# A change to a kernel

A Trainium2 kernel in raw Bass for eight cores. Each change is traced through the code before it is run; then its result is given, and at the end why.

## The inputs

From the reference program:

~~~python
D_MODEL = 1024
BATCH = 8
SEQ = 4096
DEPTH = 1
GRID_W = 64
CTX_LEN = 256
FOURIER_WIDTH = D_MODEL // 2
FOURIER_GROUPS = 4
FOURIER_GROUP_DIM = FOURIER_WIDTH // FOURIER_GROUPS
LRU_WIDTH = D_MODEL
LRU_HEADS = 8
LRU_HEAD_DIM = LRU_WIDTH // LRU_HEADS
LRU_CONV_W = 4
LRU_C = 8.0
N_DIR = 2
D_FF = 2816
N_MOD = 6
RMS_EPS = 1e-6
IN_WIDTH = FOURIER_WIDTH + 2 * LRU_WIDTH + 2 * D_MODEL
def setup_inputs(seed: int = 0) -> dict:
    key = jax.random.key(seed)
    ks = jax.random.split(key, 24)
    f32 = jnp.float32
    L, D, R, F = DEPTH, D_MODEL, LRU_WIDTH, FOURIER_WIDTH
    def nrm(k, shape, scale):
        return jax.random.normal(k, shape, f32) * scale
    a_target = jax.random.uniform(ks[12], (L, N_DIR, R), f32, 0.9, 0.999)
    sig = a_target ** (1.0 / LRU_C)
    lru_lambda = jnp.log(sig) - jnp.log1p(-sig)
    return {
        "x": nrm(ks[0], (BATCH, SEQ, D), 1.0),
        "c": nrm(ks[1], (BATCH, D), 1.0),
        "ctx": nrm(ks[2], (BATCH, CTX_LEN, D), 1.0),
        "c_ctx": nrm(ks[3], (D,), 1.0),
        "mod_w": nrm(ks[4], (L, D, N_MOD * D), 0.5 * D ** -0.5),
        "mod_b": nrm(ks[5], (L, N_MOD * D), 0.02),
        "norm1_g": 1.0 + nrm(ks[6], (L, D), 0.02),
        "norm2_g": 1.0 + nrm(ks[7], (L, D), 0.02),
        "w_in": nrm(ks[8], (L, D, IN_WIDTH), D ** -0.5),
        "lru_conv_w": nrm(ks[9], (L, LRU_CONV_W, R), LRU_CONV_W ** -0.5),
        "lru_conv_b": nrm(ks[10], (L, R), 0.02),
        "lru_ga_w": nrm(ks[11], (L, N_DIR, LRU_HEADS, LRU_HEAD_DIM, LRU_HEAD_DIM), LRU_HEAD_DIM ** -0.5),
        "lru_ga_b": nrm(ks[13], (L, N_DIR, R), 0.02),
        "lru_gx_w": nrm(ks[14], (L, N_DIR, LRU_HEADS, LRU_HEAD_DIM, LRU_HEAD_DIM), LRU_HEAD_DIM ** -0.5),
        "lru_gx_b": nrm(ks[15], (L, N_DIR, R), 0.02),
        "lru_lambda": lru_lambda,
        "w_fourier": nrm(ks[16], (L, F, D), F ** -0.5),
        "w_lru_out": nrm(ks[17], (L, R, D), R ** -0.5),
        "w_o": nrm(ks[18], (L, D, D), D ** -0.5),
        "ffn_w_up": nrm(ks[19], (L, D, 2 * D_FF), D ** -0.5),
        "ffn_conv_w": nrm(ks[20], (L, 3, 3, 2 * D_FF), 1.0 / 3.0),
        "ffn_conv_b": nrm(ks[21], (L, 2 * D_FF), 0.02),
        "ffn_w_down": nrm(ks[22], (L, D_FF, D), D_FF ** -0.5),
        "final_g": 1.0 + nrm(ks[23], (D,), 0.02),
    }
~~~

## The kernel

This version passes the check below. Parts that the changes do not touch are left out, as marked.

~~~python
import itertools
import numpy as np
import ml_dtypes
import concourse.bass as bass
import concourse.mybir as mybir
from concourse.bass_utils import run_bass_kernel_spmd
AF = mybir.ActivationFunctionType
ALU = mybir.AluOpType
F32 = mybir.dt.float32
BF16 = mybir.dt.bfloat16
SB_BASE = 16640
SB_END = 229344
# ... lines 13 to 23 left out
    def wait_ge(self, sem, v):
        if v > 0 and self.passed.get(sem, 0) < v:
            self.passed[sem] = v
            self.e.wait_ge(SEM[sem], v + BASE.get(sem, 0))
# ... lines 28 to 30 left out
def inc(name, n=1):
    COUNT[name] += n
    return SEM[name], n
def build_program():
    nc = bass.Bass("TRN2", target_bir_lowering=False)
    def din(name, shape, dt=F32):
        return nc.dram_tensor(name, list(shape), dt, kind="ExternalInput").ap()
    x_d = din("x", [NTOK, D])
    ctx_d = din("ctx", [NCTX, D])
    cvec_d = din("cvec", [128, 8, 2])
    modw_d = din("mod_w", [D, 6 * D])
    modb_d = din("mod_b", [128, 48])
    n1g_d = din("n1g", [128, 8])
    n2g_d = din("n2g", [128, 8])
    fg_d = din("final_g", [1, D])
    win_d = din("w_in", [D, 4608])
    lcw_d = din("lcw", [128, 8, 4])
    lcb_d = din("lcb", [128, 8])
    ga_d = din("ga", [128, 2048])
    gx_d = din("gx", [128, 2048])
    gab_d = din("gab", [128, 2, 8])
    gxb_d = din("gxb", [128, 2, 8])
    lam_d = din("lam", [128, 2, 8])
    wf_d = din("w_f", [512, D])
    wr_d = din("w_r", [D, D])
    wo_d = din("w_o", [D, D])
    wu_d = din("w_up", [D, 2 * DFF])
    fcq_d = din("fcq", [128, 44, 64])
    fbq_d = din("fbq", [128, 44, 4])
    i32_d = din("i32", [128, 32], BF16)
    wd_d = din("w_down", [DFF, D])
    idf_d = din("identf", [128, 128])
    idb_d = din("identb", [128, 128], BF16)
    cc_d = din("cc", [128, 384], BF16)
    fk_d = din("fk", [128, 128], BF16)
    ft_d = din("ft", [128, 17, 512], BF16)
    out_d = nc.dram_tensor("out", [NTOK, D], F32, kind="ExternalOutput").ap()
    row_s = nc.dram_tensor("row_s", [2, D], F32, kind="Internal").ap()
    wf_s = nc.dram_tensor("wf_s", [4, 128, 1024], BF16, kind="Internal").ap()
    wr_s = nc.dram_tensor("wr_s", [4, 128, 2048], BF16, kind="Internal").ap()
    wo_s = nc.dram_tensor("wo_s", [4, 128, 2048], BF16, kind="Internal").ap()
    wu_s = nc.dram_tensor("wu_s", [22, 128, 2048], BF16, kind="Internal").ap()
    wd_s = nc.dram_tensor("wd_s", [2, 128, 22, 512], BF16, kind="Internal").ap()
    zf_s = nc.dram_tensor("zf_s", [NTOK, 512], BF16, kind="Internal").ap()
# ... lines 75 to 81 stand in the diff
    class Alloc:
        def __init__(self, off):
            self.off = off
        def __call__(self, name, shape, dtype):
            n = 2 if dtype == BF16 else 4
            for d in shape[1:]:
                n *= d
            off, self.off = self.off, self.off + (n + 63) // 64 * 64
            assert self.off <= SB_END, (name, self.off)
            return nc.alloc_sbuf_tensor_at(name, list(shape), dtype, offset=off)
    sb = Alloc(SB_BASE)
    identf = sb("identf", [128, 128], F32)
    identb = sb("identb", [128, 128], BF16)
    cc = sb("cc", [128, 384], BF16)
    modc = sb("modc", [128, 48, 2], F32)
    S1 = sb("S1", [128, 2, 8], F32)
    B1 = sb("B1", [128, 2, 8], F32)
    S2 = sb("S2", [128, 8], F32)
    B2 = sb("B2", [128, 8], F32)
    n1g = sb("n1g", [128, 8], F32)
    n2g = sb("n2g", [128, 8], F32)
    lcw = sb("lcw", [128, 8, 4], F32)
    lcb = sb("lcb", [128, 8], F32)
    gab = sb("gab", [128, 2, 8], F32)
    gxb = sb("gxb", [128, 2, 8], F32)
    cneg = sb("cneg", [128, 2, 8], F32)
    cnegh = sb("cnegh", [128, 2, 8], F32)
    H0 = sb("H0", [128, 2, 8], F32)
    FBQ = sb("FBQ", [128, 44, 4], F32)
    I32 = sb("I32", [128, 32], BF16)
    small = sb("small", [128, 64], F32)
    CV = sb("CV", [128, 8, 2], F32)
    SCB = sb("SCB", [128, 8, 2], BF16)
    MODB = sb("MODB", [128, 48], F32)
    GC = sb("GC", [128, 2, 8], F32)
    EPS_AP = sb("EPS_AP", [128, 1], F32)
# ... lines 118 to 126 left out
    DYN = (sb.off + 63) // 64 * 64
    HB = [Alloc(DYN + 8192 * i)(f"HB{i}", [128, 8, 512], BF16) for i in range(NB)]
    R_OFF = DYN + 65536
    al = Alloc(R_OFF)
    ZXH = al("ZXH", [128, 4100], BF16)
    late_off = al.off
    WLF = [al("WLF0", [128, 8, 128], BF16)]
    WLR = [al("WLR0", [128, 8, 128], BF16)]
    kU_off = al.off
    WLF.append(al("WLF1", [128, 8, 128], BF16))
    WLR.append(al("WLR1", [128, 8, 128], BF16))
    WLX = al("WLX", [128, 8, 128], BF16)
    WLY = al("WLY", [128, 8, 128], BF16)
    lru_off = al.off
    LU = al("LU", [128, 4096], F32)
    LUB = al("LUB", [128, 4096], BF16)
    LSET = [(al(f"LR{i}", [128, 1024], F32), al(f"LI{i}", [128, 1024], F32), al(f"LA{i}", [128, 1024], F32)) for i in range(2)]
    LDG = al("LDG", [128, 2, 4, 128], BF16)
    LCAR = al("LCAR", [128, 16], F32)
    GTL = al("GTL", [128, 4096], BF16)
    GR = [al(f"GR{i}", [128, 512], F32) for i in range(4)]
    y_off = al.off
    LH1 = al("LH1", [128, 4096], F32)
    LHB = al("LHB", [128, 1024], F32)
    LSET.append((al("LR2", [128, 1024], F32), al("LI2", [128, 1024], F32), al("LA2", [128, 1024], F32)))
    Y = Alloc(y_off)("Y", [128, 4, 4096], BF16)
    SEM.clear()
    BASE.clear()
    COUNT.clear()
    free = []
    def need(names, soft=False):
        for n in names.split():
            handle, total = free.pop() if free and not soft else (nc.alloc_semaphore(name=n), 0)
            SEM[n], BASE[n], COUNT[n] = handle, total, total
    def over(names):
# ... lines 162 to 168 stand in the diff
        with nc.Block() as block:
            if pe:
                @block.tensor
                def _(e):
                    pe(Q(e, passed["pe"]))
            if act:
                @block.scalar
                def _(e):
                    act(Q(e, passed["act"]))
            if dve:
                @block.vector
                def _(e):
                    dve(Q(e, passed["dve"]))
            if pool:
                @block.gpsimd
                def _(e):
                    pool(Q(e, passed["pool"]))
            if sp:
                @block.sync
                def _(e):
                    sp(Q(e, passed["sp"]))
    def act_norm_stats(q, i, xt, junk):
        e, sc = q.e, small[:, (2 * i) % 64:(2 * i) % 64 + 2]
        e.activation(out=junk[:], in_=xt, func=AF.Square, accum_out=sc[:, 0:1]).then_inc(*inc("n_sum"))
        q.wait_ge("n_sum", i + 1)
        e.activation(out=sc[:, 1:2], in_=sc[:, 0:1], func=AF.Sqrt, bias=EPS_AP[:, 0:1], scale=1.0 / D).then_inc(*inc("n_rms"))
    def dve_norm_scale(q, i, xt, xs):
        e, sc = q.e, small[:, (2 * i) % 64:(2 * i) % 64 + 2]
        q.wait_ge("n_rms", i + 1)
        e.reciprocal(out=sc[:, 1:2], in_=sc[:, 1:2]).then_inc(*inc("n_rcp"))
        q.wait_ge("n_rcp", i + 1)
        q.wait_ge("n_tr", 2 * (i - 1))
        e.tensor_scalar(out=xs[i % 2][:], in0=xt, scalar1=sc[:, 1:2], scalar2=None, op0=ALU.mult).then_inc(*inc("n_xs"))
    def pe_norm_transpose(q, i, xs, banks, evicted):
        e = q.e
        q.wait_ge("n_xs", i + 1)
        for half in range(2):
# ... lines 206 to 210 left out
    def act_norm_evict(q, i, scol, bcol, dst, bank):
        q.wait_ge("n_tr", 2 * i + 1)
        for kc in range(4):
            ins = q.e.activation(out=dst(kc), in_=ps[bank][:, kc * 128:(kc + 1) * 128], func=AF.Identity,
                                 bias=bcol[:, kc:kc + 1], scale=scol[:, kc:kc + 1])
        ins.then_inc(*inc("n_eva"))
    def dve_norm_evict(q, i, scol, bcol, dst, bank):
        q.wait_ge("n_tr", 2 * i + 2)
        for kc in range(4, 8):
            ins = q.e.tensor_scalar(out=dst(kc), in0=ps[bank][:, (kc - 4) * 128:(kc - 3) * 128], scalar1=scol[:, kc:kc + 1],
                                    scalar2=bcol[:, kc:kc + 1], op0=ALU.mult, op1=ALU.add)
        ins.then_inc(*inc("n_evd"))
    need("modin silu modmm modcp lamt")
# ... lines 224 to 230 left out
    al = Alloc(lru_off)
# ... lines 232 to 236 left out
    al = Alloc(lru_off + 52480 + 4096)
# ... lines 238 to 242 left out
    def sp_mod(q):
# ... lines 244 to 246 left out
        for dst, src in ((identf, idf_d), (identb, idb_d), (cc, cc_d), (n1g, n1g_d), (n2g, n2g_d), (lcw, lcw_d), (lcb, lcb_d),
                         (gab, gab_d), (gxb, gxb_d), (cneg, lam_d), (I32, i32_d), (FBQ, fbq_d)):
            e.dma_start(out=dst[:], in_=src).then_inc(*inc("consts", 16))
# ... lines 250 to 259 left out
    def act_mod(q):
# ... lines 261 to 264 left out
        e.activation(out=cneg[:], in_=cneg[:], func=AF.Exp, scale=-1.0).then_inc(*inc("lamt"))
        q.wait_ge("lamt", 1)
        e.activation(out=cneg[:], in_=cneg[:], func=AF.Ln, bias=1.0).then_inc(*inc("lamt"))
# ... lines 268 to 295 left out
    need("n_sum n_rms n_rcp n_xs n_tr n_eva n_evd a_zfmm a_zfd a_zxmm a_zx zxc0 c_mm c_ev c_u c_ub c_gmm c_tanh c_exp c_sq c_b c_bu c_h c_h0")
# ... lines 297 to 426 left out
        e.tensor_copy(out=kUB[:], in_=kU[:]).then_inc(*inc("c_ub"))
    stage(pe_a, act_a, dve_a, pool_a, sp_a)
    over("n_sum n_rms n_rcp n_xs n_tr n_eva n_evd ctx xa0 xa1 a_zfmm a_zfd a_zxmm a_zx zxc0 c_mm c_ev")
    need("f_in0 f_in1 f_in2 f_in3 f_z0 f_z1 f_z2 f_z3 f_fk f_ft z1_st0 z1_st1 z1_st2 f_s1 f_e1 f_mm f_pq f_cc f_yd f_ya")
    al = Alloc(lru_off)
# ... lines 432 to 444 left out
    al = Alloc(lru_off)
# ... lines 446 to 450 left out
    Y_V = [Y[:, g, :].rearrange("p (k r) -> p r k", r=32) for g in range(4)]
# ... lines 452 to 533 left out
    def act_f(q):
        e = q.e
        for d in range(2):
            q.wait_ge("c_h0", d)
            for h in range(8):
                b_r, b_i, cs_ = context_gate(h)
                q.wait_ge("c_gmm", 2 * d + h // 4 + 1)
                e.activation(out=kR[:, h, :], in_=ps[b_r][:, cs_], func=AF.Tanh, bias=gab[:, d, h:h + 1], scale=0.5).then_inc(*inc("c_tanh"))
                e.activation(out=kI[:, h, :], in_=ps[b_i][:, cs_], func=AF.Tanh, bias=gxb[:, d, h:h + 1], scale=0.5).then_inc(*inc("c_tanh"))
            q.wait_ge("c_tanh", 16 * (d + 1))
            for h in range(8):
                e.activation(out=context_decay(d, h), in_=kR[:, h, :], func=AF.Exp, bias=cnegh[:, d, h:h + 1], scale=cnegh[:, d, h:h + 1]).then_inc(*inc("c_exp"))
            q.wait_ge("c_exp", 16 * d + 8)
            for h in range(8):
                e.activation(out=kR[:, h, :], in_=kR[:, h, :], func=AF.Exp, bias=cneg[:, d, h:h + 1], scale=cneg[:, d, h:h + 1]).then_inc(*inc("c_exp"))
            q.wait_ge("c_exp", 16 * d + 16)
            e.activation(out=kR[:], in_=kR[:], func=AF.Sqrt, bias=QUARTER[:, 0:1], scale=-0.25).then_inc(*inc("c_sq"))
        def mirror(ev):
# ... lines 552 to 556 left out
            dst = Y_V[g][:, 32 - k1 - k + 1:32 - k1 + 1, :][:, ::-1, ::-1]
            e.activation(out=dst, in_=src, func=AF.Copy, scale=YSCALE).then_inc(*inc("f_ya"))
# ... lines 559 to 566 left out
    def dve_f(q):
# ... lines 568 to 593 left out
        for ev in range(NEV):
# ... lines 595 to 599 left out
            dst = Y_V[g][:, k1:units[u][-1] + 1:16 if u == 0 else 1, :]
            e.tensor_scalar(out=dst, in0=src, scalar1=YSCALE, scalar2=None, op0=ALU.mult).then_inc(*inc("f_yd"))
# ... lines 602 to 614 left out
    need("y_st row_st l_gc gst0 gst1 gst2 gst3 rst0 rst1 rst2 rst3 "
# ... lines 616 to 635 left out
        for kind in kinds.split():
# ... lines 637 to 651 left out
        for kind, head, k, u in unit_list[w]:
# ... lines 653 to 711 left out
        for unit in unit_list[-1]:
# ... lines 713 to 725 left out
    def act_l(q):
        e = q.e
        def tanh_step(n):
            g = n // 2
            h, di, d, oi, hf = segment(g)
            r_, i_, a_ = LSET[g % 3]
# ... lines 732 to 737 left out
            e.activation(out=r_[:, ts_], in_=ps[b][:], func=AF.Tanh, bias=gab[:, d, h:h + 1], scale=0.5).then_inc(*inc("l_tanh"))
            q.wait_ge("l_gmm", 2 * n + 2)
            e.activation(out=i_[:, ts_], in_=ps[b + 1][:], func=AF.Tanh, bias=gxb[:, d, h:h + 1], scale=0.5).then_inc(*inc("l_tanh"))
        def decay(g):
            h, di, d, oi, hf = segment(g)
            r_, i_, a_ = LSET[g % 3]
            q.wait_ge("l_tanh", 4 * g + 4)
            e.activation(out=a_[:], in_=r_[:], func=AF.Exp, bias=cnegh[:, d, h:h + 1], scale=cnegh[:, d, h:h + 1]).then_inc(*inc("l_exp"))
        def root(g):
            r_ = LSET[g % 3][0]
            q.wait_ge("l_aa", g + 1)
            e.activation(out=r_[:], in_=r_[:], func=AF.Sqrt, bias=QUARTER[:, 0:1], scale=-0.25).then_inc(*inc("l_sq"))
        def gate(kind, head, k, u):
# ... lines 751 to 753 left out
            e.activation(out=GR[n % 4][:], in_=ps[4 + u % 4][:], func=AF.Tanh, scale=0.5).then_inc(*inc("l_eva"))
# ... lines 755 to 782 left out
    def dve_l(q):
# ... lines 784 to 806 left out
        def square(g):
            r_, i_, a_ = LSET[g % 3]
            q.wait_ge("l_exp", g + 1)
            e.tensor_tensor(out=r_[:], in0=a_[:], in1=a_[:], op=ALU.mult).then_inc(*inc("l_aa"))
        def drive(g):
            h, di, d, oi, hf = segment(g)
            r_, i_, a_ = LSET[g % 3]
            q.wait_ge("l_sq", g + 1)
            e.scalar_tensor_tensor(out=i_[:], in0=i_[:], scalar=1.0, in1=r_[:], op0=ALU.add, op1=ALU.mult).then_inc(*inc("l_b"))
# ... lines 816 to 818 left out
            e.tensor_tensor(out=i_[:], in0=i_[:], in1=LU[:, hf * TH:(hf + 1) * TH], op=ALU.mult).then_inc(*inc("l_bu"))
        def scan(g):
            h, di, d, oi, hf = segment(g)
            r_, i_, a_ = LSET[g % 3]
# ... lines 823 to 841 left out
            if d == 0:
                ins = e.tensor_tensor_scan(out=out, data0=a_[:], data1=i_[:], initial=init, op0=ALU.mult, op1=ALU.add)
            else:
                ins = e.tensor_tensor_scan(out=out[:, ::-1], data0=a_[:, ::-1], data1=i_[:, ::-1], initial=init, op0=ALU.mult, op1=ALU.add)
# ... lines 846 to 856 left out
        for unit in unit_list[-1]:
# ... lines 858 to 973 left out
                    evicted(q, kind, head, k)
                    e.dma_start(out=gate_s[k, head][:, 0 if kind == "gf" else 1, :], in_=GR[n % 4][:]).then_inc(*inc(f"gst{n % 4}", 16))
            if p == 0 and h > 0:
                result(h - 1, 2)
                result(h - 1, 3)
            if w == 30:
                q.wait_ge("l_gc", 2)
                for i in range(2):
                    e.dma_start(out=row_s[i].rearrange("(j p) -> p j", p=128), in_=GC[:, i, :], allow_slow_non_contiguous=True).then_inc(*inc("row_st", 16))
            if p == 3:
                result(h, 0)
                result(h, 1)
        result(7, 2)
        result(7, 3)
        for i in range(4):
            q.wait_ge(f"gst{i}", 16 * 32)
            q.wait_ge(f"rst{i}", 16 * 8)
        q.wait_ge("row_st", 32)
    stage(pe_l, act_l, dve_l, pool_l, sp_l)
    over("y_st row_st l_gc gst0 gst1 gst2 gst3 rst0 rst1 rst2 rst3 "
         "l_dg l_unit l_eva l_evd l_ub l_gmm l_tanh l_exp l_aa l_sq l_b l_bu l_h l_car l_hs l_ro")
    need("rows_in wf_in wr_in0 wr_in1 wr_in2 wr_in3 wo_in yb0 yb1 rb0 rb1 gg0 gg1 gg2 gg3 xq0 xq1 xq2 xq3 xq4 xq5 "
         "b_mm b_gt b_mg b_omm b_og b_x1 b_sum b_rms b_rcp b_xs b_tr b_ev")
    al = Alloc(DYN)
    H2 = al("H2", [128, 8, 2112], BF16)
    h2_end = al.off
    WF = al("WF", [128, 4, 4, 256], BF16)
    WR = al("WR", [128, 4, 8, 256], BF16)
    WO = al("WO", [128, 8, 1024], BF16)
    YB = [al(f"YB{i}", [128, 4, 512], BF16) for i in range(2)]
    RB = [al(f"RB{i}", [128, 8, 512], BF16) for i in range(2)]
    GG = [al(f"GG{i}", [128, 2, 512], F32) for i in range(4)]
    XQ = [al(f"XQ{i}", [128, D], F32) for i in range(6)]
    MG = [Alloc(ga_off)("MG0", [128, 8, 512], BF16), al("MG1", [128, 8, 512], BF16)]
    GT = [al(f"GT{i}", [128, 512], F32) for i in range(2)]
# ... lines 1009 to 1015 stand in the diff
    def b_scratch(n):
        return small[:, (2 * n) % 64:(2 * n) % 64 + 2]
    def sp_b(q):
        e = q.e
        def rows_y(blk):
            if blk >= 2:
                q.wait_ge("b_mm", 16 * (blk - 1))
            e.dma_start(out=YB[blk % 2][:], in_=y_s[blk]).then_inc(*inc(f"yb{blk % 2}", 16))
        def rows_r(blk):
            if blk >= 2:
                q.wait_ge("b_mm", 16 * (blk - 1))
            e.dma_start(out=RB[blk % 2][:], in_=r_s.rearrange("h p (b c) -> b p h c", c=512)[blk]).then_inc(*inc(f"rb{blk % 2}", 16))
        def gates(t):
            if t >= 4:
                q.wait_ge("b_mg", t - 3)
            e.dma_start(out=GG[t % 4][:], in_=gate_s[t // 8, t % 8]).then_inc(*inc(f"gg{t % 4}", 16))
        def tokens(n):
            if n >= 6:
                q.wait_ge(f"x1st{n % 6}", 64 * (n // 6))
                q.wait_ge("b_xs", n - 5)
            e.dma_start(out=XQ[n % 6][:], in_=x_q[n]).then_inc(*inc(f"xq{n % 6}", 16))
        q.wait_ge("cv_w3", 192)
        rows_y(0)
        gates(0)
        rows_r(0)
        for t in range(1, 4):
            gates(t)
        for dst, src in ((G1ROW, row_s[0:1]), (G2ROW, row_s[1:2]), (FGROW, fg_d)):
            e.dma_start(out=dst[:], in_=src.broadcast_to([128, D])).then_inc(*inc("rows_in", 16))
        e.dma_start(out=WO[:].rearrange("p (m f) c -> p m (f c)", m=4), in_=wo_s.rearrange("m p f -> p m f")).then_inc(*inc("wo_in", 16))
        for t in range(NSTEP):
            if t + 4 < NSTEP:
                gates(t + 4)
            if t % 8 == 2 and t // 8 + 1 < NB:
                rows_y(t // 8 + 1)
# ... lines 1051 to 1053 left out
    def pe_b(q):
        e = q.e
        q.wait_ge("wf_in", 16)
        for t in range(NSTEP + 10):
# ... lines 1058 to 1074 left out
                ob, j, hc = o // 8, (o % 8) // 2, o % 2
                q.wait_ge("wo_in", 16)
                q.wait_ge("b_mg", 8 * ob + 8)
                q.wait_ge("b_og", o - 1)
                for kc in range(8):
                    ins = e.matmul(ps[4 + hc][:], lhsT=MG[ob % 2][:, kc, j * 128:(j + 1) * 128], rhs=WO[:, kc, hc * 512:(hc + 1) * 512],
                                   start=kc == 0, stop=kc == 7)
                ins.then_inc(*inc("b_omm"))
            if t >= 11 and t % 2 == 1:
                n = (t - 11) // 2
                q.wait_ge("b_xs", n + 1)
                for half in range(2):
                    q.wait_ge("b_ev", 2 * (n - 1) + half + 1)
                    for c in range(4):
                        kc = half * 4 + c
                        ins = e.transpose(ps[6 + half][:, c * 128:(c + 1) * 128], XSB[n % 2][:, kc * 128:(kc + 1) * 128], identf[:])
                    ins.then_inc(*inc("b_tr"))
    def act_b(q):
        e = q.e
        def stats(n):
            sc = b_scratch(n)
            q.wait_ge("b_x1", 2 * n + 2)
            e.activation(out=JUNKB[:], in_=XQ[n % 6][:], func=AF.Square, accum_out=sc[:, 0:1]).then_inc(*inc("b_sum"))
            q.wait_ge("b_sum", n + 1)
            e.activation(out=sc[:, 1:2], in_=sc[:, 0:1], func=AF.Sqrt, bias=EPS_AP[:, 0:1], scale=1.0 / D).then_inc(*inc("b_rms"))
        def rows(n):
            for half in range(2):
                q.wait_ge("b_tr", 2 * n + half + 1)
                if n >= 24 and half == 0:
                    q.wait_ge(f"hst{n // 4 % 2}", 64)
                for c in range(4):
                    kc = half * 4 + c
                    src = ps[6 + half][:, c * 128:(c + 1) * 128]
                    pairs = src.rearrange("p (r j c) -> p r c j", r=2, c=2)
                    sc, bc = S2[:, kc:kc + 1], B2[:, kc:kc + 1]
                    if n < 16:
# ... lines 1111 to 1118 stand in the diff
                ins.then_inc(*inc("b_ev"))
        e.dma_start(out=WF[:].rearrange("p m kc c -> p m (kc c)"), in_=wf_s.rearrange("m p f -> p m f")).then_inc(*inc("wf_in", 16))
        for m in range(4):
            e.dma_start(out=WR[:, m].rearrange("p kc c -> p (kc c)"), in_=wr_s[m]).then_inc(*inc(f"wr_in{m}", 16))
        for n in range(32):
            stats(n)
            if n > 0:
                rows(n - 1)
        rows(31)
    def dve_b(q):
        e = q.e
        for t in range(NSTEP + 10):
            blk, m = t // 8, t % 8
            if t < NSTEP:
                gg = GG[t % 4]
                q.wait_ge(f"gg{t % 4}", 16 * (t // 4 + 1))
                for x in range(2):
                    q.wait_ge("b_mm", 2 * t + x + 1)
                    e.scalar_tensor_tensor(out=gg[:, x, :], in0=gg[:, x, :], scalar=1.0, in1=ps[2 * (t % 2) + x][:], op0=ALU.add,
                                           op1=ALU.mult).then_inc(*inc("b_gt"))
                q.wait_ge("b_gt", 2 * t + 2)
                if blk >= 2:
                    q.wait_ge("b_omm", 8 * (blk - 1))
                e.tensor_tensor(out=MG[blk % 2][:, m, :], in0=gg[:, 0, :], in1=gg[:, 1, :], op=ALU.add).then_inc(*inc("b_mg"))
            if 8 <= t < NSTEP + 8:
                o = t - 8
                n, hc = o // 2, o % 2
                hs = slice(hc * 512, (hc + 1) * 512)
                q.wait_ge("rows_in", 48)
                q.wait_ge("b_omm", o + 1)
                q.wait_ge("b_x1", o - 1)
                e.tensor_tensor(out=GT[hc][:], in0=ps[4 + hc][:], in1=G1ROW[:, hs], op=ALU.mult).then_inc(*inc("b_og"))
                q.wait_ge(f"xq{n % 6}", 16 * (n // 6 + 1))
                q.wait_ge("b_og", o + 1)
                e.tensor_tensor(out=XQ[n % 6][:, hs], in0=XQ[n % 6][:, hs], in1=GT[hc][:], op=ALU.add).then_inc(*inc("b_x1"))
            if t >= 10 and t % 2 == 0:
                n = (t - 10) // 2
                sc = b_scratch(n)
                q.wait_ge("b_rms", n + 1)
                e.reciprocal(out=sc[:, 1:2], in_=sc[:, 1:2]).then_inc(*inc("b_rcp"))
                q.wait_ge("b_rcp", n + 1)
                q.wait_ge("b_tr", 2 * (n - 1))
                e.tensor_scalar(out=XSB[n % 2][:], in0=XQ[n % 6][:], scalar1=sc[:, 1:2], scalar2=None, op0=ALU.mult).then_inc(*inc("b_xs"))
    def pool_b(q):
        e = q.e
        def store(n):
            q.wait_ge("b_x1", 2 * n + 2)
            for rp in range(2):
                for cp in range(2):
                    e.dma_start(out=x1_q[n, rp, cp], in_=XQ[n % 6][64 * rp + cp:64 * rp + 64:2, :]).then_inc(*inc(f"x1st{n % 6}", 64 // 4))
        def later_rows(blk):
            q.wait_ge("b_ev", 2 * (4 * blk + 4))
            for p in range(4):
                c0 = 512 * p + 128 * (blk - 4)
# ... lines 1173 to 1181 stand in the diff
        for i in range(6):
# ... lines 1183 to 1195 stand in the diff
    al = Alloc(h2_end)
    FCQ = al("FCQ", [128, 44, 64], BF16)
    PB = al("PB", [128, 22, 2048], BF16)
    U = al("U", [128, 2, 4, PL], BF16)
    RG = [al(f"rgn{i}", [128, 2048], BF16) for i in range(RGP)]
    WUP = [t[:].rearrange("p (kc c) -> p kc c", c=256) for t in RG]
    dn_off = al.off
    UT = [al(f"UT{i}", [128, 2, 4, PL], BF16) for i in range(2)]
    P = [al(f"P{i}", [128, 4, 512], BF16) for i in range(2)]
    GTG = [al(f"GTG{i}", [128, 512], F32) for i in range(2)]
    dn_end = al.off
    al = Alloc(dn_off)
    XR = [al(f"XR{i}", [128, D], F32) for i in range(5)]
    JUNKN = al("JUNKN", [128, D], BF16)
    DT = [al(f"DT{i}", [128, 512], F32) for i in range(2)]
    WDH = [al("wdh0", [128, 4, 512], BF16)]
    al = Alloc(g_off)
    WDH += [al(f"wdh{i}", [128, 4, 512], BF16) for i in range(1, 4)]
    WDP = [t[:].rearrange("p (kc c) -> p kc c", c=512) for t in RG] + WDH
    SOUT = small
    def x1_rows(half, n):
        q_, iq = n // 4, n % 4
        return q_ * 1024 + (16 * half + 4 * iq) * 32
# ... lines 1219 to 1226 stand in the diff
                q.wait_ge("u_act", use // 2 + 1)
            else:
                q.wait_ge("u_dve", (use + 1) // 2)
    def u_evict(q, s, k, copy):
        half = s // 22
        use = u_use(s, k)
# ... lines 1233 to 1248 stand in the diff
    slot_fills, slot_user = [0] * 8, [None] * 8
    def place(key, slot, used):
        slot_fills[slot] += 1
        panel_at[key] = (slot, 16 * slot_fills[slot])
        panel_after[key] = slot_user[slot]
# ... lines 1254 to 1260 stand in the diff
    def sp_g(q):
        e = q.e
        def up_panel(half, cp, wi):
            slot, _ = panel_at["up", half, cp, wi]
            after = panel_after["up", half, cp, wi]
            if after:
                q.wait_ge(*after)
            if half == 0:
                q.wait_ge("cv_wu", 352)
            e.dma_start(out=RG[slot][:], in_=wu_s[wi * 11 + cp]).then_inc(*inc(f"w{slot}", 16))
        def down_panel(half, u, g):
            nc_ = min(4, 22 - 4 * g)
            slot, _ = panel_at["down", half, u, g]
            after = panel_after["down", half, u, g]
            if after:
                q.wait_ge(*after)
            if slot >= 4:
                q.wait_ge("v_mm", 176 * (half + 1))
                q.wait_ge("v_p", 88 * (half + 1))
# ... lines 1280 to 1293 stand in the diff
            if c == 0:
                q.wait_ge("d_mm", 176 * (s // 22))
            for g in range(4):
                for p in range(4):
                    e.dma_start(out=PB[32 * g:32 * g + 32, c, 512 * p:512 * p + 512], in_=P[s % 2][32 * p:32 * p + 32, g, :]).then_inc(*inc(f"p_dma{s % 2}", 16))
        for half in range(2):
            for wi in range(2):
                up_panel(half, 0, wi)
            for c in range(22):
                s = 22 * half + c
# ... lines 1304 to 1326 stand in the diff
                if half == 1 and use < u_use(22, 4):
                    q.wait_ge("d_og", 4 * 7)
                if s == 22:
                    q.wait_ge("h2_in", 128)
                for wi in ((k // 4,) if k < 8 else (0, 1)):
                    slot, full = panel_at["up", half, c // 2, wi]
                    q.wait_ge(f"w{slot}", full)
                    w = WUP[slot]
                    for kc in range(8):
                        if k < 8:
                            o, rhs = ps[use % 4][:], H2[:, kc, (k % 4) * 512:(k % 4) * 512 + 512]
                        else:
                            o, rhs = ps[use % 4][:, 64 * wi:64 * wi + 64], H2[:, kc, 2048:2112]
                        ins = e.matmul(o, lhsT=w[:, kc, (c % 2) * 128:(c % 2) * 128 + 128], rhs=rhs, start=kc == 0, stop=kc == 7)
                ins.then_inc(*inc("u_mm"))
        def conv(s):
            half = s // 22
            q.wait_ge("u_dma", 256 * (s + 1))
            if s == 22:
                q.wait_ge("d_og", 4 * 8)
            for g in range(4):
                for wi in range(2):
                    q.wait_ge("v_dg", 2 * s + wi + 1)
                    n = 4 * s + g - 2
                    q.wait_ge("v_gelu" if wi == 0 else "v_p", n + 1)
                    ut = UT[s % 2][:, wi, g, :].rearrange("p (i j) -> p i j", j=33)
                    for nb in range(4):
                        a, b = nb // 2, nb % 2
                        m0 = (g * 4 + nb) * 4
                        ins = e.matmul(ps[4 + 2 * (g % 2) + wi][:].rearrange("p (i j) -> p i j", j=32),
                                       lhsT=DG[(2 * s + wi) % 3][:, m0:m0 + 4, :].rearrange("p o c -> p (o c)"),
                                       rhs=ut[:, a:a + 16, b:b + 32], start=nb == 0, stop=nb == 3)
                    ins.then_inc(*inc("v_mm"))
        def down(half, u):
# ... lines 1361 to 1367 stand in the diff
                if u == 0 and c == 21:
                    q.wait_ge("p_dma1", 256 * 11 * (half + 1))
                elif u == 0 and c == 1:
                    q.wait_ge("p_dma1", 256 * (11 * (half + 1) - 1))
                slot, full = panel_at["down", half, u, c // 4]
                q.wait_ge(f"w{slot}", full)
                for j in range(4):
                    t = 4 * tg + j
                    ins = e.matmul(ps[down_banks(u)[j]][:], lhsT=PB[:, c, t * 128:(t + 1) * 128], rhs=WDP[slot][:, c % 4, :], start=c == 0, stop=c == 21)
                ins.then_inc(*inc("d_mm"))
        for half in range(2):
            for c in range(22):
                up(22 * half + c)
                if c > 0:
                    conv(22 * half + c - 1)
            conv(22 * half + 21)
            for u in range(8):
                down(half, u)
    def out_tile(half, j):
        return 16 * half + j
    def down_over(q):
        q.wait_ge("o_out", 16)
        for i in range(5):
            q.wait_ge(f"os{i}", 64 * len([t for t in range(16) if t % 5 == i]))
    def act_g(q):
        e = q.e
        def copy(dst, src):
            return e.activation(out=dst, in_=src, func=AF.Copy)
        def ends(half, u):
            for j in range(4):
                t = out_tile(half, 4 * (u // 2) + j)
                sc = SOUT[:, 32 + (2 * t) % 32:32 + (2 * t) % 32 + 2]
                q.wait_ge("d_x1", 4 * (8 * half + u) + j + 1)
                q.wait_ge("o_out", t - 8)
                e.activation(out=JUNKN[:], in_=XR[t % 5][:], func=AF.Square, accum_out=sc[:, 0:1]).then_inc(*inc("o_sum"))
                q.wait_ge("o_sum", t + 1)
                e.activation(out=sc[:, 1:2], in_=sc[:, 0:1], func=AF.Sqrt, bias=EPS_AP[:, 0:1], scale=1.0 / D).then_inc(*inc("o_rms"))
        for half in range(2):
# ... lines 1406 to 1412 stand in the diff
                    s -= 1
                    for g in range(4):
                        n = 4 * s + g
                        q.wait_ge("v_mm", 2 * n + 1)
                        q.wait_ge("v_p", n - 1)
                        if s == 22:
                            down_over(q)
                        e.activation(out=GTG[n % 2][:], in_=ps[4 + 2 * (g % 2)][:], func=AF.Gelu_apprx_tanh, bias=FBQ[:, s % 22, g:g + 1]).then_inc(*inc("v_gelu"))
            if half == 0:
                for u in range(2, 8, 2):
                    ends(half, u - 1)
                ends(half, 7)
            else:
                for u in range(1, 8, 2):
                    ends(half, u)
    def dve_g(q):
        e = q.e
        def copy(dst, src):
            return e.tensor_copy(out=dst, in_=src)
        def residual(half, u):
            hc = u % 2
            hs = slice(hc * 512, (hc + 1) * 512)
            for j in range(4):
                o = 4 * (8 * half + u) + j
                t = out_tile(half, 4 * (u // 2) + j)
                q.wait_ge("d_mm", 22 * (8 * half + u) + 22)
                q.wait_ge("d_x1", o - 1)
                e.tensor_tensor(out=DT[o % 2][:], in0=ps[down_banks(u)[j]][:], in1=G2ROW[:, hs], op=ALU.mult).then_inc(*inc("d_og"))
                q.wait_ge("d_og", o + 1)
                q.wait_ge(f"xr{t % 5}", 16 * (t // 5 + 1))
                e.tensor_tensor(out=XR[t % 5][:, hs], in0=XR[t % 5][:, hs], in1=DT[o % 2][:], op=ALU.add).then_inc(*inc("d_x1"))
        def ends(half, u):
            for j in range(4):
                t = out_tile(half, 4 * (u // 2) + j)
                rc = SOUT[:, 32 + (2 * t) % 32 + 1:32 + (2 * t) % 32 + 2]
                q.wait_ge("o_rms", t + 1)
                e.reciprocal(out=rc, in_=rc).then_inc(*inc("o_rcp"))
                q.wait_ge("o_rcp", t + 1)
                e.scalar_tensor_tensor(out=XR[t % 5][:], in0=XR[t % 5][:], scalar=rc, in1=FGROW[:], op0=ALU.mult, op1=ALU.mult).then_inc(*inc("o_out"))
        for half in range(2):
# ... lines 1453 to 1459 stand in the diff
                    s -= 1
                    for g in range(4):
                        n = 4 * s + g
                        q.wait_ge("v_mm", 2 * n + 2)
                        q.wait_ge("v_gelu", n + 1)
                        if s == 22:
                            down_over(q)
                        if s >= 2:
                            q.wait_ge(f"p_dma{s % 2}", 256 * (s // 2))
                        e.scalar_tensor_tensor(out=P[s % 2][:, g, :], in0=ps[5 + 2 * (g % 2)][:], scalar=FBQ[:, 22 + s % 22, g:g + 1], in1=GTG[n % 2][:],
                                               op0=ALU.add, op1=ALU.mult).then_inc(*inc("v_p"))
            for u in range(8):
                if u > 0:
                    residual(half, u - 1)
                if u >= 2 and u % 2 == 0:
                    ends(half, u - 1)
            residual(half, 7)
            ends(half, 7)
    def pool_g(q):
        e = q.e
        e.dma_start(out=FCQ[:], in_=fcq_d).then_inc(*inc("taps", 16))
        e.memset(U[:], 0.0).then_inc(*inc("u_pad"))
        q.wait_ge("taps", 16)
        def diag(s, wi):
            d = 2 * s + wi
            q.wait_ge("v_mm", 8 * ((d - 3) // 2) + (7 if d % 2 == 1 else 8))
            e.tensor_tensor(out=DG[d % 3][:], in0=I32[:].unsqueeze(1).broadcast_to([128, 64, 32]),
                            in1=FCQ[:, 2 * (s % 22) + wi, :].unsqueeze(2).broadcast_to([128, 64, 32]), op=ALU.mult).then_inc(*inc("v_dg"))
        def residual_in(half, j):
            t = out_tile(half, j)
            if t >= 5:
                q.wait_ge(f"os{t % 5}", 64 * (t // 5))
            r0 = x1_rows(half, j)
            e.dma_start(out=XR[t % 5][:], in_=x1_s[r0:r0 + 128, :]).then_inc(*inc(f"xr{t % 5}", 16))
        def result(half, j):
            t = out_tile(half, j)
            ch, iq = j // 4, j % 4
            q.wait_ge("o_out", t + 1)
            for i in range(4):
                e.dma_start(out=out_v[ch // 2, ch % 2, 16 * half + 4 * iq + i], in_=XR[t % 5][32 * i:32 * i + 32, :]).then_inc(*inc(f"os{t % 5}", 16))
        for half in range(2):
            for c in range(22):
# ... lines 1502 to 1504 left out
                for wi in range(2):
                    diag(s, wi)
                if s == 21:
                    q.wait_ge("u_dma", 256 * 22)
                    e.memset(U[:, :, 2:4, 33 * 16:33 * 17], 0.0).then_inc(*inc("u_pad"))
            q.wait_ge("v_mm", 8 * 22 * (half + 1))
            q.wait_ge("v_p", 4 * 22 * (half + 1))
# ... lines 1512 to 1541 left out
    C, S = np.cos(ang), np.sin(ang)
# ... lines 1543 to 1550 left out
def _patch_taps(w):
    w = w.reshape(3, 3, 2, 22, 4, 32)
    t = np.zeros((2, 2, 32, 22, 2, 4, 2, 2, 2, 2), np.float32)
    for pr, pc, a, b, ro, co in itertools.product(range(2), repeat=6):
        dr, dc = 2 * a - 1 + pr - ro, 2 * b - 1 + pc - co
        if abs(dr) <= 1 and abs(dc) <= 1:
            t[pr, pc, :, :, :, :, a, b, ro, co] = w[dr + 1, dc + 1].transpose(3, 1, 0, 2)
# ... lines 1558 to 1604 left out
~~~

## The check

Each version is built for the chip and then run in the instruction-level simulator with its race detector on. The run must end, and the outputs must be finite and agree with the reference within bounds. A version can fail by a data race, a semaphore race, a deadlock, NaN or inf, wrong values, a read of memory that it has not written, or a refusal by the build. The simulator fills memory that was never written with NaN and refuses most reads of bytes that still belong to an earlier tile.

## Change 1, to the kernel above

~~~diff
--- before.py
+++ after.py
@@ -75,7 +75,8 @@
     y_s = nc.dram_tensor("y_s", [8, 128, 4, 512], BF16, kind="Internal").ap()
     gate_s = nc.dram_tensor("gate_s", [8, 8, 128, 2, 512], F32, kind="Internal").ap()
     r_s = nc.dram_tensor("r_s", [8, 128, 4096], BF16, kind="Internal").ap()
-    h2_s = nc.dram_tensor("h2_s", [128, 8, 2112], BF16, kind="Internal").ap()
+    keep_s = nc.dram_tensor("keep_s", [22, 128, 2, 66], BF16, kind="Internal").ap()
+    h2_s = nc.dram_tensor("h2_s", [128, 8, 2048], BF16, kind="Internal").ap()
     z1_s = nc.dram_tensor("z1_s", [32, 128, 512], BF16, kind="Internal").ap()
     x1_s = nc.dram_tensor("x1_s", [NTOK, D], F32, kind="Internal").ap()
     ps = [nc.alloc_psum_tensor(f"ps{i}", [128, 512], F32) for i in range(8)]
@@ -162,7 +163,7 @@
         for n in names.split():
             free.append((SEM[n], COUNT[n]))
     need("mw0 mw1 wax waf mwl wlx wly wlf0 wlf1 wlr0 wlr1 gates cv_w3 cv_wu cv_wd taps "
-         "x1st0 x1st1 x1st2 x1st3 x1st4 x1st5 hst0 hst1 hal xr0 xr1 xr2 xr3 xr4 os0 os1 os2 os3 os4", soft=True)
+         "x1st0 x1st1 x1st2 x1st3 x1st4 x1st5 hst0 hst1 xr0 xr1 xr2 xr3 xr4 os0 os1 os2 os3 os4", soft=True)
     need("consts zxpad ctx xa0 xa1 zf_st0 zf_st1 zf_st2")
     passed = {k: {} for k in ("pe", "act", "dve", "pool", "sp")}
     def stage(pe=None, act=None, dve=None, pool=None, sp=None):
@@ -1009,7 +1010,6 @@
     XSB = [al(f"XSB{i}", [128, D], F32) for i in range(2)]
     JUNKB = al("JUNKB", [128, D], BF16)
     HST = [al(f"HST{i}", [128, 8, 4, 128], BF16) for i in range(2)]
-    HAL = al("HAL", [128, 8, 64], BF16)
     x_q = x_d.rearrange("(q p) d -> q p d", p=128)
     x1_q = x1_s.rearrange("(rp cp i j) d -> i rp cp j d", rp=2, cp=2, i=32)
     NSTEP = 8 * NB
@@ -1111,8 +1111,6 @@
                         dst = H2[:, kc, 0:2048].rearrange("p (r c i j) -> p i r c j", r=2, c=2, i=16)[:, n]
                     else:
                         dst = HST[n // 4 % 2][:, kc].rearrange("p (r c) (i j) -> p i r c j", r=2, i=4)[:, n % 4]
-                    if n == 15:
-                        e.activation(out=HAL[:, kc, :].rearrange("p (c j) -> p c j", c=2), in_=pairs[:, 1], func=AF.Identity, bias=bc, scale=sc)
                     if n == 16:
                         e.activation(out=H2[:, kc, 2048:2112].rearrange("p (c j) -> p c j", c=2), in_=pairs[:, 0], func=AF.Identity, bias=bc, scale=sc)
                     ins = e.activation(out=dst, in_=pairs, func=AF.Identity, bias=bc, scale=sc)
@@ -1173,9 +1171,6 @@
                 e.dma_start(out=h2_s[:, :, c0:c0 + 128], in_=HST[blk % 2][:, :, p, :]).then_inc(*inc(f"hst{blk % 2}", 16))
         for n in range(32):
             store(n)
-            if n == 18:
-                q.wait_ge("b_ev", 32)
-                e.dma_start(out=h2_s[:, :, 2048:2112], in_=HAL[:]).then_inc(*inc("hal", 16))
             if n >= 21 and n % 4 == 1:
                 later_rows(n // 4 - 1)
         later_rows(7)
@@ -1183,13 +1178,12 @@
             q.wait_ge(f"x1st{i}", 64 * len(range(i, 32, 6)))
         for i in range(2):
             q.wait_ge(f"hst{i}", 128)
-        q.wait_ge("hal", 16)
     stage(pe_b, act_b, dve_b, pool_b, sp_b)
     over("rows_in wf_in wr_in0 wr_in1 wr_in2 wr_in3 wo_in yb0 yb1 rb0 rb1 gg0 gg1 gg2 gg3 xq0 xq1 xq2 xq3 xq4 xq5 "
          "b_mm b_gt b_mg b_omm b_og b_x1 b_sum b_rms b_rcp b_xs b_tr b_ev")
     PL = 17 * 33
     RGP = 4
-    need("h2_in w0 w1 w2 w3 w4 w5 w6 w7 u_pad u_mm u_act u_dve u_dma v_dg v_mm v_gelu v_p p_dma0 p_dma1 d_mm d_og d_x1 o_sum o_rms o_rcp o_out")
+    need("h2_in w0 w1 w2 w3 w4 w5 w6 w7 u_pad u_keep u_back u_mm u_act u_dve u_dma v_dg v_mm v_gelu v_p p_dma0 p_dma1 d_mm d_og d_x1 o_sum o_rms o_rcp o_out")
     al = Alloc(g_off)
     DG = [al(f"DG{i}", [128, 64, 32], BF16) for i in range(3)]
     assert al.off <= DYN
@@ -1219,8 +1213,10 @@
     out_v = out_d.rearrange("(i rp j cp) d -> rp cp i j d", rp=2, j=32, cp=2)
     def down_banks(u):
         return [4 * (u % 2) + j for j in range(4)]
+    def u_parts(s):
+        return 9 if s < 22 else 8
     def u_use(s, k):
-        return 9 * s + k
+        return 9 * s + k if s < 22 else 9 * 22 + 8 * (s - 22) + k
     def u_done(q, use):
         if use >= 0:
             if use % 2 == 0:
@@ -1233,16 +1229,15 @@
         bank = ps[use % 4]
         q.wait_ge("u_mm", use + 1)
         q.wait_ge("u_dma", 256 * s)
+        q.wait_ge("u_keep", 32 * min(s, 22))
         q.wait_ge("u_pad", 1 if half == 0 else 2)
         if k < 8:
             wi, ch = k // 4, k % 4
             rp, cp = ch // 2, ch % 2
             dst = U[:, wi, 2 * (1 - rp) + 1 - cp, :].rearrange("p (i j) -> p i j", j=33)[:, rp:rp + 16, cp:cp + 32]
             return copy(dst, bank[:].rearrange("p (i j) -> p i j", j=32))
-        r = 16 if half == 0 else 0
-        pr = 1 if half == 0 else 0
         for cp in range(2):
-            dst = U[:, :, 2 * pr + 1 - cp, 33 * r + cp:33 * r + cp + 32]
+            dst = U[:, :, 3 - cp, 33 * 16 + cp:33 * 16 + cp + 32]
             ins = copy(dst, bank[:, 0:128].rearrange("p (w c j) -> p w c j", w=2, c=2)[:, :, cp, :])
         return ins
     panel_at, panel_after = {}, {}
@@ -1254,7 +1249,7 @@
         slot_user[slot] = used
     for half_ in range(2):
         for i_ in range(22):
-            place(("up", half_, i_ // 2, i_ % 2), i_ % 4, ("u_mm", u_use(22 * half_ + 2 * (i_ // 2) + 1, 8) + 1))
+            place(("up", half_, i_ // 2, i_ % 2), i_ % 4, ("u_mm", u_use(22 * half_ + 2 * (i_ // 2) + 2, 0)))
         for i_ in range(48):
             u_, g_ = i_ // 6, i_ % 6
             place(("down", half_, u_, g_), (2, 3, 0, 1, 4, 5, 6, 7)[i_ % 8], ("d_mm", 22 * (8 * half_ + u_) + 4 * g_ + min(4, 22 - 4 * g_)))
@@ -1280,14 +1275,25 @@
             q.wait_ge("cv_wd", 352)
             e.dma_start(out=WDP[slot][:, 0:nc_, :], in_=wd_s[u % 2][:, 4 * g:4 * g + nc_, :]).then_inc(*inc(f"w{slot}", 16))
         def turn_u(s):
-            for k in range(9):
+            for k in range(u_parts(s)):
                 u_done(q, u_use(s, k))
+            if s >= 22:
+                q.wait_ge("u_back", 32 * (s - 21))
             q.wait_ge("v_mm", 8 * (s - 1))
             if s == 22:
                 down_over(q)
             for g in range(4):
                 for p in range(4):
                     e.dma_start(out=UT[s % 2][32 * p:32 * p + 32, :, g, :], in_=U[32 * g:32 * g + 32, :, p, :]).then_inc(*inc("u_dma", 16))
+            if s < 22:
+                for wi in range(2):
+                    e.dma_start(out=keep_s[s][:, wi].rearrange("p (r j) -> p r j", r=2), in_=U[:, wi, 0:2, 33 * 16:33 * 17]).then_inc(*inc("u_keep", 16))
+        def turn_back(s):
+            q.wait_ge("u_keep", 32 * 22)
+            q.wait_ge("u_dma", 256 * s)
+            q.wait_ge("u_pad", 2)
+            for wi in range(2):
+                e.dma_start(out=U[:, wi, 0:2, 0:33], in_=keep_s[s - 22][:, wi].rearrange("p (r j) -> p r j", r=2)).then_inc(*inc("u_back", 16))
         def turn_p(s):
             c = s % 22
             q.wait_ge("v_p", 4 * s + 4)
@@ -1304,23 +1310,27 @@
                 if c % 2 == 1 and c < 21:
                     for wi in range(2):
                         up_panel(half, c // 2 + 1, wi)
+                if s == 22:
+                    turn_back(s)
                 turn_u(s)
                 if c > 0:
                     turn_p(s - 1)
+                if 22 <= s < 43:
+                    turn_back(s + 1)
             for g in range(4):
                 down_panel(half, 0, g)
             turn_p(22 * half + 21)
-            q.wait_ge("u_mm", u_use(22 * half + 21, 8) + 1)
+            q.wait_ge("u_mm", u_use(22 * half + 22, 0))
             for u in range(8):
                 for g in range(4 if u == 0 else 0, 6):
                     down_panel(half, u, g)
                 if half == 0:
-                    e.dma_start(out=H2[:, u, :], in_=h2_s[:, u, :]).then_inc(*inc("h2_in", 16))
+                    e.dma_start(out=H2[:, u, 0:2048], in_=h2_s[:, u, :]).then_inc(*inc("h2_in", 16))
     def pe_g(q):
         e = q.e
         def up(s):
             half, c = s // 22, s % 22
-            for k in range(9):
+            for k in range(u_parts(s)):
                 use = u_use(s, k)
                 if use >= 4:
                     u_done(q, use - 4)
@@ -1361,7 +1371,7 @@
             tg = u // 2
             q.wait_ge("d_og", 4 * (8 * half + u - 1))
             if u == 0:
-                for k in range(9):
+                for k in range(u_parts(22 * half + 21)):
                     u_done(q, u_use(22 * half + 21, k))
                 q.wait_ge("p_dma0", 256 * 11 * (half + 1))
             for c in range(22):
@@ -1406,7 +1416,7 @@
             for c in range(23):
                 s = 22 * half + c
                 if c < 22:
-                    for k in range(9):
+                    for k in range(u_parts(s)):
                         if u_use(s, k) % 2 == 0:
                             u_evict(q, s, k, copy).then_inc(*inc("u_act"))
                 if c > 0:
@@ -1453,7 +1463,7 @@
             for c in range(23):
                 s = 22 * half + c
                 if c < 22:
-                    for k in range(9):
+                    for k in range(u_parts(s)):
                         if u_use(s, k) % 2 == 1:
                             u_evict(q, s, k, copy).then_inc(*inc("u_dve"))
                 if c > 0:
~~~

### Trace

1. Hunks in order.
 - `keep_s` [22,128,2,66] is added; `h2_s` shrinks from 2112 to 2048 columns.
 - `hal` leaves the soft semaphores, and `HAL` leaves the SBUF of stage b.
 - The `n == 15` activation into `HAL`, its store at `n == 18` and its wait are removed.
 - `u_keep` and `u_back` are added to the stage g names.
 - `u_parts` gives 9 or 8; `u_use` renumbers half 1; `u_evict` waits on `u_keep` and fixes part 8 to planes 3-cp, row 16.
 - Panel release counts become `u_use(…+2, 0)`.
 - `turn_u` waits on `u_back` and stores kept rows; `turn_back` is new, with two call sites.
 - The H2 reload covers 0:2048; loops over 9 become loops over `u_parts`.

2. Removal of HAL. Does anything printed still need it? It fed only `h2_s[:, :, 2048:2112]`, which the reload put into H2 for part 8 of half 1. Part 8 now runs only for s < 22, and there H2 2048:2112 comes from the surviving `n == 16` activation. The removed `b_ev` 32 wait guarded only the HAL read; `later_rows(4)` at n=21 has its own wait of 40. `later_rows` columns end at 512*3+128*3+128 = 2048, equal to the new `h2_s` width. The reload shapes are both [128,2048], and 8 increments of 16 still give 128. Nothing is orphaned in the printed lines.

3. Are the kept bytes the right halo? Part k with rp=1 writes plane 2*0+1-cp, rows 1..16, because of `rp:rp+16`. Image index i=15 therefore lands in row 16 of planes 0:2. HAL held n=15, `pairs[:, 1]`: the same i=15, rp=1 row. The old half 1 code put it at plane 1-cp, row 0, column cp. The new store takes `U[:, wi, 0:2, 33*16:33*17]`, whose columns are also cp..cp+31 in plane 1-cp, and the load writes columns 0:33 of the same planes. The one spare column is zero from the first memset and travels as zero. Chunk indices s and s-22 match, and so does wi. The value is the same matmul of the same bf16 rows, so the content agrees.

4. Shapes and legality. `keep_s[s][:, wi]` is [128,66], split to [128,2,33]; the U side is [128,2,33] with steps 561 and 1. Partitions are dim 0, and the last dimension is contiguous with 66-byte runs. Each s writes all 2*66 columns, so no unwritten DRAM is read. bf16 starts at an even byte, which meets element alignment.

5. Numbering. s=0: uses 0..8; s=21: 189..197; s=22: 198..205; s=43: 366..373. The sequence has no gap, so parity still alternates between ACT and DVE, and `use % 4` still rotates the banks. `u_done(197)` asks `u_dve` 99, the number of odd uses up to 197; `u_done(198)` asks `u_act` 100, the number of even uses 0..198. In half 1 the first four uses, 198..201, are those below `u_use(22,4)` = 202, and each waits `d_og` 28. That value covers u=6, the last down step on banks 0..3. The bank handoff survives the shift.

6. Panel counts. For half 0, i=0: `u_use(2,0)` = 18, the uses of s=0 and s=1. i=20: `u_use(22,0)` = 198. Half 1, i=20: `u_use(44,0)` = 198+176 = 374, which is the total of `u_mm`. The SP wait before the down panels is likewise 198 and then 374. Both values are reached and neither is early.

7. Can a half 0 eviction overwrite row 16 before its store has read it? Eviction of s waits `32 * min(s, 22)`. At s=1 it waits 32, both stores of s=0; at s=21, 672; at s≥22, 704. The store of s is issued after `u_done` for every part of s, and those evictions had already passed the 32*s wait, so no later increment can stand in for an earlier one. The DMA page of the Trainium skill warns that partial counts of a shared semaphore prove nothing; here every wait asks for the whole total issued so far. This one is ordered.

8. Is reading `keep_s` ordered after its writes? `turn_back` first waits `u_keep` 704, all 22 pairs landed. The Trainium skill's DMA page says the issuing queue does not order such a pair and that the completion semaphore does, and that semaphore is awaited.

9. Writes of `turn_back` into U. Row 0 of planes 0:2 is read by the UT DMAs. `turn_back(s)` waits `u_dma` 256*s: s=22, 5632; s=23, 5888, all reads of s=22; s=43, 11008. Concurrent evictions of s write rows 1..16 of planes 0:2 or rows 0..15 of planes 2:4, hence no shared byte. The second memset writes planes 2:4 row 16, also disjoint, and `u_pad` 2 is awaited as well. The stores of s=21 read planes 0:2 row 16, which that memset does not touch either.

10. Does UT see the loaded row? `turn_u(s)` waits `32 * (s - 21)`: 32 at s=22, 64 at 23, 704 at 43. Calls made by then are 22..s, exactly s-21 pairs. `turn_back(s+1)` follows `turn_u(s)` in SP order, so no later increment can satisfy the wait. The guard `22 <= s < 43` gives 23..43, and `s == 22` gives 22.

11. Could SP block for ever? At c=0 of half 1, `turn_back(22)` needs `u_pad` 2. Pool raises that after `u_dma` 256*22, issued by `turn_u(21)`, and after the diagonals of s=21. The last of these, d=43, needs `v_mm` 8*20+7 = 167, during conv(20). All of this precedes the half 0 down steps, which SP has already driven. Later, `turn_back(s+1)` waits only on UT copies that SP has itself issued. The intervening `turn_p(s-1)` needs conv(s-1), which PE runs after up(s), and up(s) needs no `turn_back` that SP has not yet issued. No cycle appears. Lines 1502 to 1504 are left out; the rest rests on the printed calls.

12. Part 8 in half 0: planes 3-cp, row 16, as before for pr=1. In half 1 that row must be zero; the memset of `U[:, :, 2:4, 33*16:33*17]` closes it, and evictions there wait `u_pad` 2. In `down`, `u_parts(22*half+21)` gives 9 and then 8, so half 1 waits only for uses 366..373, which exist.

13. Semaphores. Stage g now names 29, while the stage b list just released holds 33, so the two additions come from the free list. Both start at their recorded base and are fully awaited by evictions or `turn_u`.

14. Weighing. No fault was met. The riskiest new access is the DMA write of row 0 of planes 0:2 in `turn_back`, closed by `q.wait_ge("u_dma", 256 * s)` before it and the `u_back` wait in `turn_u` after it. The remaining doubt is a use of the old numbering in lines left out. The forecast is that the version passes.

Verdict before the run: it passes the check (chance of passing: 90 in 100).

### Result

The version failed with a data race.

~~~text
RaceCondition: Single-core race (core 0)
WRITE(U_13055) without proper synchronization with prior op WRITE(U_13055) that updates c_exp to 688, but this WRITE only waited on c_exp >= 672. The prior op is SDMA packets on HWDGE queue of SP (qSPDynamicHW) engines 0,1,2,3,4,5,6,7,8,9,10,11,12,13,14,15 (#1163 on engine 0).
The two writes touch different bytes of one aligned 4-byte SBUF block, which the hardware read-modify-writes as a unit.
Prior Instruction I-24206 :  SP DMACopy out=[dt.bfloat16@U_13055_set:[[4488, 128], [561, 2], [1, 33]]] in=[dt.bfloat16@keep_s_set:[[132, 128], [33, 2], [1, 33]]] queue=qSPDynamicHW mode=Copy oob_is_err=True cce_op=AluOpType.bypass single_packet=False ant_dge_precooked=True  update:S[c_exp]+=16
Current Instruction I-21966 : DVE TensorCopy out=[dt.bfloat16@U_13055_set+34:[[4488, 128], [33, 16], [1, 32]]] in=[dt.float32@ps1_set:[[512, 128], [1, 512]]]  update:S[c_ub]++1
~~~

## Trying a fix

The prior write starts at offset 0 of `U` and of `keep_s`: `turn_back(22)`, wi 0, element runs 0..32 and 561..593. The current write reads `ps1` into offset 34, which is part k=3 of s=22: use 201, odd, hence DVE, and 201 % 4 = 1. Its last element is 34+33*15+31 = 560. `PL` is 561, so 560 and 561 fill bytes 1120..1123. Step 9 compared bytes, not 4-byte blocks. `c_exp` is the handle reused by `u_back`; 672 is its base, 688 the first increment, so the eviction waited for none of it. For wi 1 (k=7) the pair is 2804 and 2805. `turn_back`, added by the change, set this off. The eviction of s has to wait for both loads of s. A wait in `u_evict` covers k=3 and k=7 on either engine; the opposite order is already held by `u_done` and `u_dma`.

~~~diff
--- before.py
+++ after.py
@@ -1231,4 +1231,5 @@
         q.wait_ge("u_dma", 256 * s)
         q.wait_ge("u_keep", 32 * min(s, 22))
+        q.wait_ge("u_back", 32 * (s - 21))
         q.wait_ge("u_pad", 1 if half == 0 else 2)
         if k < 8:
~~~

For s below 22 the new wait vanishes; from s=22 it asks for exactly the pairs issued up to `turn_back(s)`. The new risk is a cycle: `turn_back(s)` follows `turn_u(s-1)` and `turn_p(s-2)`, whose `conv(s-2)` needs only `up(s-1)`, so evictions of s hold none of it up. `turn_back(s+1)` follows the `u_back` wait of `turn_u(s)`, so counts stay ordered. Other `turn_back` edges share no block with evicted elements. A hidden second fault is the remaining doubt. Chance of passing: 88 in 100.

The patched version passed the check.

The pass confirms that ordering the evictions of s behind `turn_back(s)` closes the race, in the check and not on a chip. It adds more order than needed: `u_evict` holds all eight parts back, while k=3 and k=7 alone share a block with the load. Both of these run on DVE, since 198+8*(s-22)+k is odd for both, so this race needs no wait on ACT. "Needs only `up(s-1)`" is false: `conv` also waits `u_dma`, `v_dg`, `v_gelu` and `v_p`.

## Why change 1 failed

The rule comes from the message: a DMA write and an engine write in one aligned 4-byte SBUF block need an order, even on different bytes.

Before the change engines wrote row 0. For wi=0, `u_done(q, use - 4)` put part 3 before part 8. For wi=1 no printed wait orders parts 7 and 8, yet that version passed.

The Trainium skill's DMA page says that transfers below 512 B read-modify-write, so harm on a chip is plausible. It was not run there.

The trace in hindsight. Step 9 went wrong: "Concurrent evictions of s write rows 1..16 of planes 0:2 or rows 0..15 of planes 2:4, hence no shared byte". The sentence is true of bytes, but it assumed that disjoint bytes settle a pair of writes, and the row-by-row view hid that plane 0's last row touches plane 1's row 0.

Step 4 had noted the step of 561 and the 66-byte runs. An odd step in 2-byte elements was the sign to test the plane's ends.

Step 14 named the right access but accepted `q.wait_ge("u_dma", 256 * s)` and the `u_back` wait in `turn_u`. The first orders earlier UT reads and the second the later UT copy; neither orders the evictions of the same s. The patched version adds that order in `u_evict`. Of the deciding steps, 5, 8 and 10 hold.

To carry over. Where nothing orders a DMA write and an engine write in SBUF, compute the end bytes of every run of both and check that no aligned 4-byte block holds bytes of each, across plane boundaries too.
